# A change to a kernel

A Trainium2 kernel in raw Bass. Each change is traced through the code before it is run; then its result is given, and at the end why.

## The inputs

From the reference program:

~~~python
D_MODEL = 1024
BATCH = 1
SEQ = 512
DEPTH = 2
N_MIXERS = 2
N_Q_HEADS = 16
N_KV_HEADS = 2
HEAD_DIM = 64
QKV_DIM = (N_Q_HEADS + 2 * N_KV_HEADS) * HEAD_DIM
WINDOW = 128
ATTN_BLOCK = 128
N_REL_BUCKETS = 32
REL_MAX_DISTANCE = 128
CONV_DIM = D_MODEL
CONV_WIDTH = 3
N_GROUPS = 4
EXPERTS_PER_GROUP = 8
N_EXPERTS = N_GROUPS * EXPERTS_PER_GROUP
TOP_K_IN_GROUP = 2
EXPERT_FF = 512
MOE_BLOCK = 128
RMS_EPS = 1e-5
N_ATTN_LAYERS = (DEPTH + 1) // 2
N_CONV_LAYERS = DEPTH // 2
kernel_name = "hybrid_swa_shortconv_hmoe"
_drawn_inputs = setup_inputs
def setup_inputs(seed: int = 0) -> dict:
    key = jax.random.key(seed)
    ks = jax.random.split(key, 24)
    f32 = jnp.float32
    nrm = lambda k, shape, s: (jax.random.normal(k, shape, f32) * s)
    D = D_MODEL
    return {
        "x": nrm(ks[0], (BATCH, SEQ, D), 1.0),
        "norm_mix": 1.0 + nrm(ks[1], (DEPTH, D), 0.02),
        "norm_ffn": 1.0 + nrm(ks[2], (DEPTH, D), 0.02),
        "final_norm": 1.0 + nrm(ks[3], (D,), 0.02),
        "rel_bias": nrm(ks[4], (N_REL_BUCKETS, N_Q_HEADS), 0.5),
        "attn_w_qkv": nrm(ks[5], (N_ATTN_LAYERS, D, QKV_DIM), D ** -0.5),
        "attn_b_qkv": nrm(ks[6], (N_ATTN_LAYERS, QKV_DIM), 0.02),
        "attn_w_o": nrm(ks[7], (N_ATTN_LAYERS, N_Q_HEADS * HEAD_DIM, D), (N_Q_HEADS * HEAD_DIM) ** -0.5),
        "attn_b_o": nrm(ks[8], (N_ATTN_LAYERS, D), 0.02),
        "attn_sinks": nrm(ks[9], (N_ATTN_LAYERS, N_Q_HEADS), 1.0),
        "conv_w_in": nrm(ks[10], (N_CONV_LAYERS, D, 3 * CONV_DIM), D ** -0.5),
        "conv_w": nrm(ks[11], (N_CONV_LAYERS, CONV_WIDTH, CONV_DIM), CONV_WIDTH ** -0.5),
        "conv_w_out": nrm(ks[12], (N_CONV_LAYERS, CONV_DIM, D), CONV_DIM ** -0.5),
        "moe_w_group": nrm(ks[13], (DEPTH, D, N_GROUPS), D ** -0.5),
        "moe_b_group": nrm(ks[14], (DEPTH, N_GROUPS), 0.01),
        "moe_w_expert": nrm(ks[15], (DEPTH, D, N_EXPERTS), D ** -0.5),
        "moe_b_expert": nrm(ks[16], (DEPTH, N_EXPERTS), 0.01),
        "moe_w_gate_up": nrm(ks[17], (DEPTH, N_EXPERTS, D, 2 * EXPERT_FF), D ** -0.5),
        "moe_w_down": nrm(ks[18], (DEPTH, N_EXPERTS, EXPERT_FF, D), EXPERT_FF ** -0.5),
    }
def setup_inputs(seed=0):
    import zlib
    import numpy as np
    out = dict(_drawn_inputs(seed))
    spreads = {}
    factors = {}
    for name, (base, spread) in spreads.items():
        noise = np.random.default_rng([zlib.crc32(name.encode()), seed]).standard_normal(out[name].shape)
        drawn = base * np.exp(spread * noise) if base else spread * noise
        out[name] = __import__('jax').numpy.asarray(drawn.astype(out[name].dtype))
    for name, factor in factors.items():
        out[name] = (out[name] * factor).astype(out[name].dtype)
    return out
~~~

## The kernel

This version passes the check below. Parts that the changes do not touch are left out, as marked.

~~~python
from contextlib import ExitStack
import concourse.bass as bass
from concourse import mybir
P = 128
F32R = mybir.dt.float32r
F32 = mybir.dt.float32
I32 = mybir.dt.int32
U32 = mybir.dt.uint32
ALU = mybir.AluOpType
ACT = mybir.ActivationFunctionType
X = mybir.AxisListType.X
BLOCK = 64
BIG_SLOTS = 2
SMALL_SLOTS = 2
RMS_EPS = 1e-5
MASKED = -1e30
# ... lines 17 to 23 stand in the diff
    import numpy as np
    exact = BUCKETS // 2
    d = np.arange(WINDOW)
# ... lines 27 to 30 left out
def build_trunk(nc, x, norm_mix, norm_ffn, final_norm, rel_bias, w_qkv, b_qkv, w_o, b_o, sinks,
                w_in, conv_w, w_out, w_group, b_group, w_expert, b_expert, w_gate_up, w_down, out):
    _, T, D = x.shape
    TT, DT = T // P, D // P
    L, E = w_gate_up.shape[0], w_gate_up.shape[1]
    FF = w_down.shape[2]
    FT = FF // P
    NG = w_group.shape[2]
    EG = E // NG
    H = sinks.shape[1]
    HD = 64
    KV = (w_qkv.shape[2] - H * HD) // (2 * HD)
    HG = H // KV
    GP = 8
    NR = GP + E
    ROUNDS = T // BLOCK
    HALF = D // 2
    PAIRS = E // 2
    LAST_CUTS = 4
    NONE = 2 * T
    with ExitStack() as ctx:
        def sb(name, shape, dt=F32):
            return ctx.enter_context(nc.sbuf_tensor(name, shape, dt))
        def sem(name):
            return ctx.enter_context(nc.semaphore(name))
        ctx.enter_context(nc.allow_non_contiguous_dma(reason="small parameters, once"))
        shared = {"big": [P, BIG_SLOTS, DT, D],
                  "small": [P, SMALL_SLOTS, FT, D],
                  "xr": [P, TT, D],
                  "xt": [P, DT, T],
                  "arena": [P, ARENA]}
        with ExitStack() as first:
            plain = {k: first.enter_context(nc.sbuf_tensor(k, shape, F32)) for k, shape in shared.items()}
        rounded = {k: sb(k + "_parts", shape, F32R) for k, shape in shared.items()}
        big, small, xr, xt, arena = (plain[k] for k in shared)
        h = sb("h", [P, TT, D])
        gain = sb("gain", [P, D])
        ident = sb("ident", [P, P])
        upper = sb("upper", [P, P])
        ones = sb("ones", [P, P])
        iota = sb("iota", [P, BLOCK])
        base = sb("base", [P, TT])
        wr = sb("wr", [P, DT, NR])
        br = sb("br", [P, NR])
        eps = sb("eps", [P, 1])
        warm = sb("warm", [P, 1])
        ss = sb("ss", [P, TT])
        rstd = sb("rstd", [P, TT])
        rank = sb("rank", [P, TT, E])
# ... lines 80 to 92 stand in the diff
                    n *= s
                a = arena[:, self.at:self.at + n]
                self.at += n
                assert self.at <= ARENA, self.at
# ... lines 97 to 101 left out
        cut = Carve()
        bias = cut(KV, HG, 2 * P)
        scores = cut(2, HG, 2 * P)
        probsT = cut(HG, 2, P)
        bo = cut(D)
        keys = cut(KV, T)
        values = cut(TT, KV * HD)
        bq = cut(DT + 2)
        bk = bq[:, DT:DT + 1]
        bv = bq[:, DT + 1:DT + 2]
        sink = cut(KV, HG)
        peak = cut(3, HG)
        sums = cut(3, HG)
        sink_e = cut(3, HG)
        rden = cut(3, HG)
        valuesT = probsT.rearrange("p a b c -> p (a b c)")[:, 0:T]
        early_small = scores.rearrange("p a b c -> p (a b c)")
        toe = early_small[:, 0:3 * P]
# ... lines 120 to 126 stand in the diff
        def parts(a):
            return bass.AP(tensor=rounded[a.tensor.name], offset=a.offset, ap=[list(x) for x in a.ap])
# ... lines 129 to 152 stand in the diff
        x_in = [sem(f"x_in{t}") for t in range(TT)]
        rows_done = sem("rows_done")
        consts_ready = sem("consts_ready")
# ... lines 156 to 160 left out
        dve_step = sem("dve_step")
# ... lines 162 to 179 left out
        squares = sem("squares")
# ... lines 181 to 185 left out
        xt_ps = sem("xt_ps")
# ... lines 187 to 209 left out
        oT_ready = sem("oT_ready")
        mix_ps = sem("mix_ps")
        mix_used = sem("mix_used")
# ... lines 213 to 232 stand in the diff
                self.hid_ready = sem(f"hid_ready_{tag}")
                self.turned = sem(f"turned_{tag}")
                self.hidT_ready = sem(f"hidT_ready_{tag}")
                self.down_done = sem(f"down_done_{tag}")
                self.row_ready = [sem(f"row_ready{j}_{tag}") for j in range(2)]
                self.scattered = [sem(f"scattered{j}_{tag}") for j in range(2)]
        main = [Stage(f"m{l}") for l in range(L)]
        over = [Stage(f"o{l}") for l in range(L)]
# ... lines 241 to 243 left out
        QC = D // QUARTERS
        BIG_EXPERT = [2, 2 + E + QUARTERS + 1]
        BIG_CONV = 2 + E
# ... lines 247 to 251 left out
        def down_slot(odd, j):
            return (late.rearrange("p a b c -> p (a b) c"), xt[:].rearrange("p (a b) c -> p a (b c)", a=FT))[j] \
# ... lines 254 to 270 left out
        CONV_W = DT * 3 * P
# ... lines 272 to 276 left out
        def out_weights(k):
            at = 2 * CONV_W + k * D if k < 2 else (k - 2) * D
# ... lines 279 to 284 left out
        def _(sp):
            def load_big(n, src, dst):
                sp.dma_start(dst, src).then_inc(big_in[big_slot(n)], 16)
            def load_experts_over(l):
                sp.wait_ge(route_ready, l + 1)
                most = sp.value_load(fullest[0:1, 0:1], min_val=0, max_val=T)
                with sp.If(most > BLOCK):
                    with sp.Fori(1, ROUNDS) as r:
                        with sp.If(most > r * BLOCK):
                            with sp.Fori(0, PAIRS) as i:
                                sp.wait_ge(over[l].selected, r * PAIRS + i + (1 - PAIRS))
# ... lines 296 to 301 left out
                            sp.wait_ge(over[l].down_done, r * E)
# ... lines 303 to 354 left out
            sp.dma_start(sink_row, sinks[0:1, :].to_broadcast([P, H])).then_inc(attn_in, 16)
            load_big(0, w_qkv[0, :, 0:H * HD].rearrange("(k p) n -> p k n", p=P), big[:, 0])
            sp.dma_start(bo, b_o[0:1, :].to_broadcast([P, D])).then_inc(bo_in, 16)
# ... lines 358 to 368 left out
            sp.dma_start(br[:, 0:NG], b_group[0:1, :].to_broadcast([P, NG])).then_inc(router_in[0], 16)
            sp.dma_start(br[:, GP:NR], b_expert[0:1, :].to_broadcast([P, E])).then_inc(router_in[0], 16)
            load_experts(0, [(pT_ps, 4 * TT * KV), (mix_ps, 2 * TT)], [(mix_ps, 2 * TT), (mix_ps, 2 * TT)])
            load_experts_over(0)
            for q in range(QUARTERS):
# ... lines 374 to 378 left out
                if q < BIG_SLOTS:
                    sp.wait_ge(main[0].gu_done, E - BIG_SLOTS + q + 1)
# ... lines 381 to 392 left out
            for t in range(TT):
                sp.wait_ge(xr_ready, 4 * TT + t + 1)
                sp.dma_start(out[0, t * P:(t + 1) * P, :], xr[:, t, :]).then_inc(out_done, 16)
            sp.wait_ge(out_done, 16 * TT)
        @block.gpsimd
        def _(pool):
            nc.gpsimd.memset(eps[:], RMS_EPS).then_inc(eps_ready, 1)
            nc.gpsimd.memset(ident[:], 0.0).then_inc(pool_step, 1)
# ... lines 401 to 414 left out
            for v in range(2):
                cols = slice(v * KV * HD, (v + 1) * KV * HD)
                nc.gpsimd.tensor_copy(parts(high[:, :, cols]), w[:, :, cols]).then_inc(kv_high, 1)
                pool.wait_ge(kv_high, v + 1)
                nc.gpsimd.tensor_tensor(parts(w[:, :, cols]), w[:, :, cols], parts(high[:, :, cols]), ALU.subtract)\
# ... lines 420 to 426 left out
            for k in range(DT):
                w, high = mix_weights(k)
                nc.gpsimd.tensor_copy(parts(high), w).then_inc(wo_high, 1)
                pool.wait_ge(wo_high, k + 1)
                nc.gpsimd.tensor_tensor(parts(w), w, parts(high), ALU.subtract).then_inc(wo_split, 1)
            def scatter(S, l, j, i):
                pool.wait_ge(S.row_ready[j], i + 1)
                pool.sem_inc(pool_mark, 1)
                nc.gpsimd.indirect_dma_start(
                    out=rows_dram[l], out_offset=bass.IndirectOffsetOnAxis(ap=where[:, j:j + 1], axis=0),
                    in_=y_rows[:, j, :], in_offset=None,
# ... lines 438 to 443 stand in the diff
                pool.wait_ge(route_ready, l + 1)
                most = pool.value_load(fullest[0:1, 0:1], min_val=0, max_val=T)
                with pool.If(most > BLOCK):
                    with pool.Fori(1, ROUNDS) as r:
                        with pool.If(most > r * BLOCK):
                            with pool.Fori(0, PAIRS) as i:
                                for j in range(2):
                                    scatter(over[l], l, j, r * PAIRS + i - PAIRS)
                                for j in range(2):
                                    pool.wait_ge(over[l].scattered[j], (r * PAIRS + i + (1 - PAIRS)) * 16)
# ... lines 454 to 463 left out
        def _(act):
            def load_gain(i):
                src = [norm_mix[0:1, :], norm_ffn[0:1, :], norm_mix[1:2, :], norm_ffn[1:2, :],
                       final_norm.rearrange("(a d) -> a d", a=1)][i]
                act.dma_start(gain[:], src.to_broadcast([P, D])).then_inc(gain_in, 16)
            def load_router(l):
                act.dma_start(wr[:, :, 0:NG], w_group[l].rearrange("(p k) n -> p k n", p=P)).then_inc(router_in[l], 16)
                act.dma_start(wr[:, :, GP:NR], w_expert[l].rearrange("(p k) n -> p k n", p=P)).then_inc(router_in[l], 16)
                act.dma_start(br[:, 0:NG], b_group[l:l + 1, :].to_broadcast([P, NG])).then_inc(router_in[l], 16)
                act.dma_start(br[:, GP:NR], b_expert[l:l + 1, :].to_broadcast([P, E])).then_inc(router_in[l], 16)
            def root(i, t):
                if i == 0:
                    act.wait_ge(x_in[t], 16)
                elif i % 2 == 1:
# ... lines 478 to 484 stand in the diff
                nc.scalar.activation(rstd[:, t:t + 1], ss[:, t:t + 1], ACT.Sqrt,
                                     bias=eps[:], scale=1.0 / D).then_inc(root_ready, 1)
            def take_turned(i, t):
                if i in (0, 2):
                    if i == 2 and t == 0:
                        act.wait_ge(h_ready, 2)
                    for half in range(2):
                        act.wait_ge(xt_ps, 8 * i + 2 * t + half + 1)
                        nc.scalar.activation(parts(xt[:, 4 * half:4 * half + 4, t * P:(t + 1) * P]),
                                             ps[(2 * t + half) % 4][:].rearrange("p (a b) -> p a b", b=P), ACT.Copy)\
                            .then_inc(xt_high, 1)
                    return
# ... lines 497 to 502 stand in the diff
                    if t >= 1 and i < 4:
                        take_turned(i, t - 1)
# ... lines 505 to 510 stand in the diff
            act.wait_ge(eps_ready, 1)
            nc.scalar.activation(warm[:], eps[:], ACT.Sqrt)
            def split_high(w, high):
                nc.scalar.activation(parts(high), w, ACT.Copy).then_inc(w_high, 1)
# ... lines 515 to 521 left out
            nc.scalar.activation(keys[HD:P, 0, :], keys[0:HD, 0, :], ACT.Copy)
            nc.scalar.activation(keys[0:HD, 1, :], keys[HD:P, 1, :], ACT.Copy).then_inc(keys_ready, 1)
            def att_exp(u):
# ... lines 525 to 528 left out
                for k in range(HG):
                    nc.scalar.activation(unit_scores[b][:, k, 0:hi], unit_scores[b][:, k, 0:hi], ACT.Exp,
                                         bias=peak[:, b, k:k + 1], accum_out=sums[:, b, k:k + 1])\
                        .then_inc(probs_ready, 1)
            def att_scale(u):
# ... lines 534 to 536 left out
                for k in range(HG // 2, HG):
                    nc.scalar.activation(unit_scores[b][:, k, 0:hi], unit_scores[b][:, k, 0:hi], ACT.Copy,
                                         scale=rden[:, b, k:k + 1]).then_inc(scaled_act, 1)
            def att_turn(u):
                for f in range(4):
                    act.wait_ge(pT_ps, 4 * u + f + 1)
                    nc.scalar.activation(probsT[:, 2 * f:2 * f + 2],
                                         turned_bank(u, f)[:].rearrange("p (a c q) -> p a c q", a=2, c=2),
                                         ACT.Copy).then_inc(pT_ready, 1)
            def att_take_out(u):
                n, g = u // KV, u % KV
                act.wait_ge(o_ps, u + 1)
                nc.scalar.activation(parts(xt[:, 4 * g:4 * g + 4, n * P:(n + 1) * P]),
                                     ps[6][:].rearrange("p (a b) -> p a b", b=P), ACT.Copy).then_inc(oT_high, 1)
# ... lines 551 to 559 left out
            att_take_out(U - 1)
            def router(l):
                act.wait_ge(shift_ready, 2 * l + 1)
# ... lines 563 to 574 stand in the diff
            def take_hidden(S, n, j):
                act.wait_ge(S.turned, n + 1)
                nc.scalar.activation(hidT[:, j], ps[4 + j][:, 0:FT * BLOCK].rearrange("p (a b) -> p a b", a=FT),
                                     ACT.Copy).then_inc(S.hidT_ready, 1)
# ... lines 579 to 590 stand in the diff
                pair(S, PAIRS - 1, last=True)
                act.wait_ge(route_ready, l + 1)
                most = act.value_load(fullest[0:1, 0:1], min_val=0, max_val=T)
                with act.If(most > BLOCK):
                    with act.Fori(1, ROUNDS) as r:
# ... lines 596 to 601 stand in the diff
                            act.nop()
                        act.nop()
                    act.nop()
                with act.Else():
                    act.nop()
# ... lines 607 to 612 stand in the diff
                    act.wait_ge(conv_in[q % 2], 16 * 3 * (q // 2 + 1))
                if j >= 2:
                    act.wait_ge(gates_ps, j - 1)
# ... lines 616 to 628 left out
            for j in range(DT):
# ... lines 630 to 632 left out
                nc.scalar.activation(c_gate[:, j % 2, :], ps[3 * (j % 2) + 1][:], ACT.Copy).then_inc(c_ready, 1)
# ... lines 634 to 637 left out
                    split_out(range(5))
                if j == DT - 1:
                    split_out(range(5, DT))
# ... lines 641 to 646 stand in the diff
            def turn_tile(i, t):
                pe.wait_ge(xr_ready, TT * i + t + 1)
                for half in range(2):
# ... lines 650 to 652 left out
                    for a in range(4):
                        d = half * 4 + a
                        mm = nc.tensor.transpose(ps[f % 4][:, a * P:(a + 1) * P],
                                                 xr[:, t, d * P:(d + 1) * P], ident[:])
                    mm.then_inc(xt_ps, 1)
# ... lines 658 to 663 left out
            def split_product(bank, left, left_low, right, right_low, start, stop):
                for a, b in ((left, right), (left, right_low), (left_low, right)):
                    mm = nc.tensor.matmul(bank, parts(a), parts(b), start=start and a is left and b is right,
                                          stop=stop and a is left_low)
                return mm
# ... lines 669 to 671 left out
            nc.tensor.transpose(ps[6][0:H, 0:BUCKETS], rel[0:BUCKETS, :], ident[0:BUCKETS, 0:BUCKETS])
# ... lines 673 to 676 left out
            for v in range(2):
                pe.wait_ge(kv_split, v + 1)
                cols = slice(v * KV * HD, (v + 1) * KV * HD)
                for k in range(DT):
                    mm = split_product(ps[4 + v][:], high[:, k, cols], w[:, k, cols], xt[:, k, :], xt_low[:, k],
                                       k == 0, k == DT - 1)
                mm.then_inc(qk_ps, 1)
            for j in range(DT):
# ... lines 685 to 687 left out
                for k in range(DT):
                    mm = split_product(ps[4 + j % 2][:], high[:, k, :], w[:, k, :], xt[:, k, :], xt_low[:, k],
                                       k == 0, k == DT - 1)
                mm.then_inc(qk_ps, 1)
                if j == 1:
                    for t in range(TT):
                        mm = nc.tensor.transpose(ps[7][:, t * P:(t + 1) * P], valuesT[:, t * P:(t + 1) * P], ident[:])
                    mm.then_inc(values_ps, 1)
            U = TT * KV
            def att_scores(u):
                n, g = u // KV, u % KV
                hi = 1 if n == 0 else 2
                for hh in range(HG):
# ... lines 701 to 706 left out
                    mm = nc.tensor.matmul(ps[bank][:, col:col + hi * P],
# ... lines 708 to 710 left out
                    if hh % 4 == 3:
                        mm.then_inc(score_ps, 1)
            def att_turn(u):
                n = u // KV
                for f in range(4):
# ... lines 716 to 721 left out
                    for a in range(2):
                        for c in range(2):
                            if n == 0 and c == 1:
                                continue
                            mm = nc.tensor.transpose(turned_bank(u, f)[:, (2 * a + c) * P:(2 * a + c + 1) * P],
                                                     unit_scores[u % 3][:, 2 * f + a, c * P:(c + 1) * P], ident[:])
                    mm.then_inc(pT_ps, 1)
            def att_out(u):
# ... lines 730 to 733 left out
                last = 0 if n == 0 else 1
                for c in range(last + 1):
                    for half in range(2):
                        mm = nc.tensor.matmul(ps[6][half * HD:(half + 1) * HD, :],
# ... lines 738 to 740 left out
                mm.then_inc(o_ps, 1)
# ... lines 742 to 751 left out
            def logits(l, t):
# ... lines 753 to 756 left out
                for d in range(DT):
                    mm = nc.tensor.matmul(ps[4][:, t * NR:(t + 1) * NR], xt[:, d, t * P:(t + 1) * P], wr[:, d, :],
                                          start=(d == 0), stop=(d == DT - 1))
                mm.then_inc(logits_ps, 1)
            def project(first, i, product):
                for t in range(TT):
                    for ks in ([range(5), range(5, DT)] if t == 0 else [range(DT)]):
                        for half in range(2):
# ... lines 765 to 767 left out
                            for k in ks:
                                mm = product(ps[6 + f % 2][:], t, half, k)
                            if k == DT - 1:
                                mm.then_inc(mix_ps, 1)
# ... lines 772 to 778 left out
            def attention_product(bank, t, half, k):
# ... lines 780 to 782 left out
                cols = slice(half * HALF, (half + 1) * HALF)
# ... lines 784 to 787 left out
            def router(l):
                pe.wait_ge(mask_ready, l + 1)
                ranks = ps[5][:, 0:TT * E].rearrange("p (t e) -> p t e", e=E)
                nc.tensor.matmul(ranks[:, 0:TT], upper[:], rt[:, :, 224:256], start=True, stop=False)
                for t in range(TT - 1):
                    mm = nc.tensor.matmul(ranks[:, t + 1:TT], ones[:],
                                          rt[:, t:t + 1, 224:256].to_broadcast([P, TT - 1 - t, E]),
                                          start=False, stop=(t == TT - 2))
# ... lines 796 to 811 stand in the diff
                    if cuts and k % (DT // LAST_CUTS) == 0:
                        pe.wait_ge(cuts[k * LAST_CUTS // DT], 16)
                    for half in range(2):
                        mm = nc.tensor.matmul(ps[2 + j][half * BLOCK:(half + 1) * BLOCK, :],
                                              xg[:, k, j * BLOCK:(j + 1) * BLOCK], w[:, k, half * FF:(half + 1) * FF],
                                              start=(k == 0), stop=(k == DT - 1))
                mm.then_inc(S.gu_done, 1)
            def turn_hidden(S, n, j):
                pe.wait_ge(S.hid_ready, n + 1)
                pe.sem_inc(pe_mark, 1)
                for k in range(FT):
                    mm = nc.tensor.transpose(ps[4 + j][:, k * BLOCK:(k + 1) * BLOCK],
                                             hid[BLOCK:P, j, k * P:(k + 1) * P], ident[BLOCK:P, BLOCK:P])
                mm.then_inc(S.turned, 1)
            def down(S, n, j, w):
                pe.wait_ge(S.hidT_ready, n + 1)
                for k in range(FT):
                    for half in range(2):
                        mm = nc.tensor.matmul(ps[6 + j][half * BLOCK:(half + 1) * BLOCK, :], hidT[:, j, k, :],
                                              w[:, k, half * HALF:(half + 1) * HALF],
                                              start=(k == 0), stop=(k == FT - 1))
                mm.then_inc(S.down_done, 1)
# ... lines 834 to 844 stand in the diff
                def finish(m, odd, j):
                    down_loaded(pe, l, m, odd, j)
                    down(S, (m * 2 + odd) * 2 + j, j, down_slot(odd, j))
                def pair(m, odd):
                    i = m * 2 + odd
                    up(i, 0)
# ... lines 851 to 859 stand in the diff
                    pair(m, 1)
                    pair(m + 1, 0)
# ... lines 862 to 867 left out
                pe.wait_ge(route_ready, l + 1)
                most = pe.value_load(fullest[0:1, 0:1], min_val=0, max_val=T)
                with pe.If(most > BLOCK):
                    with pe.Fori(1, ROUNDS) as r:
# ... lines 872 to 879 stand in the diff
                                    gate_up(over[l], j, big[:, j])
                                for j in range(2):
                                    turn_hidden(over[l], q * 2 + j, j)
                                    down(over[l], q * 2 + j, j, small[:, j])
# ... lines 884 to 892 left out
            for j in range(DT):
# ... lines 894 to 897 left out
                for g in range(3):
                    for k in range(DT):
                        mm = split_product(ps[3 * (j % 2) + g][:], high[:, 3 * k + g, :], w[:, 3 * k + g, :],
                                           xt[:, k, :], xt_low[:, k], k == 0, k == DT - 1)
                mm.then_inc(gates_ps, 1)
# ... lines 903 to 915 left out
        def _(dve):
            steps = [0]
            V = nc.vector
            def step(ins):
                ins.then_inc(dve_step, 1)
                steps[0] += 1
                dve.wait_ge(dve_step, steps[0])
# ... lines 923 to 933 left out
            def take_turned(i, t):
# ... lines 935 to 942 left out
                dve.wait_ge(xt_ps, 8 * i + 2 * t + 2)
# ... lines 944 to 961 left out
            for b, lo, hi in bucket_bounds():
                x0, x1 = P - 1 + lo, P + hi
                ins = V.tensor_copy(toe[0:H, x0:x1], ps[6][0:H, b:b + 1].to_broadcast([H, x1 - x0]))
            ins.then_inc(toe_ready, 1)
# ... lines 966 to 968 left out
            def split_low(n, w, high):
                dve.wait_ge(w_high, n + 1)
                V.tensor_tensor(parts(w), w, parts(high), ALU.subtract).then_inc(w_split, 1)
# ... lines 972 to 974 left out
            for g in range(KV):
                half = slice(g * HD, (g + 1) * HD)
                ins = V.tensor_scalar(backwards(keys[half, g, :]), ps[4][half, :], bk[half, :], None, ALU.add)
            ins.then_inc(qk_ready, 1)
# ... lines 979 to 991 left out
            def att_bias(u):
# ... lines 993 to 996 left out
                for hh in range(HG):
# ... lines 998 to 1000 left out
                    ins = V.tensor_tensor_reduce(unit_scores[b][:, k, 0:hi], ps[k // 2][:, (k % 2) * 2 * P:(k % 2) * 2 * P + hi],
                                                 bias[:, g, k, 0:hi], 1.0, PAD, ALU.add, ALU.max, peak[:, b, k:k + 1])
                    ins.then_inc(score_ready, 1)
# ... lines 1004 to 1021 left out
            def att_take_out(u):
                n, g = u // KV, u % KV
                dve.wait_ge(oT_high, u + 1)
                V.tensor_tensor(parts(xt_low[:, 4 * g:4 * g + 4, n]), ps[6][:].rearrange("p (a b) -> p a b", b=P),
                                parts(xt[:, 4 * g:4 * g + 4, n * P:(n + 1) * P]), ALU.subtract).then_inc(oT_ready, 1)
# ... lines 1027 to 1054 left out
            def router(l):
# ... lines 1056 to 1072 left out
                for t in range(TT):
                    ins = V.max(gm[:, t, :], gp[:, t, :])
# ... lines 1075 to 1077 left out
                V.tensor_tensor(eg, lg[:, :, 0:NG], gm[:, :, 0:1].to_broadcast([P, TT, NG]),
                                ALU.subtract).then_inc(shift_ready, 1)
                dve.wait_ge(shift_ready, 2 * l + 1)
                step(V.tensor_copy(gi, idx[:, :, 0:1]))
                step(V.tensor_tensor(og, iota[:, 0:NG].unsqueeze(1).to_broadcast([P, TT, NG]),
                                     gi.to_broadcast([P, TT, NG]), ALU.is_equal))
                step(V.tensor_tensor(prod.rearrange("p t (g j) -> p t g j", g=NG),
                                     lg[:, :, GP:NR].rearrange("p t (g j) -> p t g j", g=NG),
                                     og.unsqueeze(3).to_broadcast([P, TT, NG, EG]), ALU.mult))
                step(V.tensor_reduce(ig, prod.rearrange("p t (g j) -> p t j g", g=NG), X, ALU.add))
                for t in range(TT):
                    ins = V.max(em[:, t, :], ig[:, t, :])
                step(ins)
                for t in range(TT):
                    V.max_index(idx[:, t, :], em[:, t, :], ig[:, t, :])
                V.tensor_tensor(p2, em[:, :, 1:2], em[:, :, 0:1], ALU.subtract).then_inc(shift_ready, 1)
                dve.wait_ge(shift_ready, 2 * l + 2)
                step(V.tensor_copy(rt[:, :, 29:31], idx[:, :, 0:2]))
                step(V.scalar_tensor_tensor(out=rt[:, :, 29:31], in0=gi.to_broadcast([P, TT, 2]), scalar=float(EG),
                                            in1=rt[:, :, 29:31], op0=ALU.mult, op1=ALU.add))
                V.tensor_tensor(m2, io, i2.to_broadcast([P, TT, E]), ALU.is_equal)
                step(V.tensor_tensor(m12, io, i1.to_broadcast([P, TT, E]), ALU.is_equal))
                V.tensor_tensor(m12, m12, m2, ALU.add).then_inc(mask_ready, 1)
                dve.wait_ge(mask_ready, l + 1)
                V.scalar_tensor_tensor(out=dest[:], in0=m2, scalar=-float(T),
                                       in1=base[:].unsqueeze(2).to_broadcast([P, TT, E]), op0=ALU.mult, op1=ALU.add)
                dve.wait_ge(exp_ready, 2 * l + 2)
                step(V.tensor_reduce(gs, eg, X, ALU.add))
# ... lines 1106 to 1126 stand in the diff
                                silu[BLOCK:P, j, :].rearrange("q (p k) -> q p k", p=P),
# ... lines 1128 to 1134 stand in the diff
                    for c in range(2):
                        ins = V.tensor_scalar(where_f[c * BLOCK:(c + 1) * BLOCK, j:j + 1],
                                              ps[4][j * BLOCK:(j + 1) * BLOCK, j:j + 1], -2.0, float(2 * NONE + c),
                                              ALU.mult, ALU.add)
                ins.then_inc(S.where_ready, 1)
            def take_rows(S, n, i, j, free=None):
                dve.wait_ge(S.down_done, n + 1)
                if j == 0:
                    dve.wait_ge(S.where_ready, i + 1)
                    if free is not None:
# ... lines 1145 to 1148 left out
            def experts(l):
                S = main[l]
                find_rows(S, 0)
                def pair(i, free, last=False):
                    if not last:
# ... lines 1154 to 1157 left out
                    if not last:
# ... lines 1159 to 1164 left out
                dve.wait_ge(route_ready, l + 1)
                most = dve.value_load(fullest[0:1, 0:1], min_val=0, max_val=T)
                with dve.If(most > BLOCK):
                    for j in range(2):
                        dve.wait_ge(S.scattered[j], 16 * PAIRS)
                    with dve.Fori(1, ROUNDS) as r:
                        with dve.If(most > r * BLOCK):
                            V.tensor_scalar(rank[:], rank[:], -float(BLOCK), None, ALU.add).then_inc(round_ready[l], 1)
                            dve.wait_ge(round_ready[l], r)
                            dve.sem_inc(dve_mark, 1)
                            with dve.Fori(0, PAIRS) as i:
# ... lines 1176 to 1182 left out
                                for j in range(2):
                                    dve.wait_ge(over[l].scattered[j], (q + 1) * 16)
# ... lines 1185 to 1196 left out
            for b in range(2):
                ins = V.memset(z[:, b, 0:2], 0.0)
            step(ins)
            dve.wait_ge(router_in[1], 16 * 7)
            for j in range(DT):
# ... lines 1202 to 1211 left out
                V.tensor_tensor(parts(gated_low[:, j, :]), conv, parts(gated[:, j, :]), ALU.subtract).then_inc(conv_ready, 1)
# ... lines 1213 to 1240 left out
~~~

## The check

Each version is built for the chip and then run in the instruction-level simulator with its race detector on. The run must end, and the outputs must be finite and agree with the reference within bounds. A version can fail by a data race, a semaphore race, a deadlock, NaN or inf, wrong values, a read of memory that it has not written, or a refusal by the build. The simulator fills memory that was never written with NaN and refuses most reads of bytes that still belong to an earlier tile.

## Change 1, to the kernel above

~~~diff
--- before.py
+++ after.py
@@ -17,7 +17,7 @@
 PAD = -3e38
 WINDOW = 128
 BUCKETS = 32
-ARENA = 13056
+ARENA = 13328
 MAX_DIST = 128
 def bucket_bounds():
     import math
@@ -80,13 +80,14 @@
         dest = sb("dest", [P, TT, E])
         gate1 = sb("gate1", [P, TT])
         gate2 = sb("gate2", [P, TT])
+        most_f = sb("most_f", [P, 1])
         fullest = sb("fullest", [P, 1], I32)
         ps = [ctx.enter_context(nc.psum_tensor(f"ps{i}", [P, 512], F32)) for i in range(8)]
         toeplitz = nc.dram_tensor("toeplitz", [H, 3 * P], F32, kind="Internal").ap()
         rows_dram = [nc.dram_tensor(f"rows{l}", [2 * NONE, HALF], F32, kind="Internal").ap() for l in range(L)]
         class Carve:
-            def __init__(self):
-                self.at = 0
+            def __init__(self, at=0):
+                self.at = at
             def __call__(self, *shape):
                 n = 1
                 for s in shape:
@@ -120,7 +121,7 @@
         rel = early_small[:, 3 * P:3 * P + H]
         b_rows = early_small[:, 4 * P:5 * P]
         sink_row = early_small[:, 5 * P:5 * P + H]
-        squared = keys.rearrange("p a b -> p (a b)")
+        squares_at = keys.rearrange("p a b -> p (a b)")
         def backwards(a):
             *lead, (step, n) = [list(x) for x in a.ap]
             return bass.AP(tensor=a.tensor, offset=a.offset + (n - 1) * step, ap=[*lead, [-step, n]])
@@ -129,24 +130,28 @@
         xt_low = xr[:].rearrange("p t (d c) -> p d t c", c=P)
         spare = small[:].rearrange("p s a b -> p (s a b)")
         cut = Carve()
+        gated = cut(DT, T)
+        gated_low = cut(DT, T)
+        behind = cut.at
         c_gate = cut(2, T)
         z = cut(2, T + 2)
         conv = cut(T)
-        gated = cut(DT, T)
-        gated_low = cut(DT, T)
         cw = cut(3, DT)
         cut = Carve()
+        late = cut(2, 2, D)
         rt = cut(TT, 256)
-        sel = cut(TT, 2, BLOCK)
-        dcol = cut(TT, 2)
         xg = cut(DT, 2 * BLOCK)
         silu = cut(2, FF)
-        hid = cut(2, FF)
         hidT = cut(2, FT, BLOCK)
+        sel = cut(TT, 2, BLOCK)
+        assert cut.at == behind
+        x_high = cut(TT, D)
         y_rows = cut(2, HALF)
+        dcol = cut(TT, 2)
         where_f = cut(2)
         where = cut(2).bitcast(I32)
-        late = cut(2, 2, D)
+        picked = rt.rearrange("p t c -> p (t c)")
+        hid = gain[:].rearrange("p (j f) -> p j f", j=2)
         early = xt[:].rearrange("p (a k b) c -> p a k (b c)", a=2, k=2)
         stage = [early[:, 0], early[:, 1], late[:, 0], late[:, 1]]
         assert L == 2 and T == 512 and D == 1024 and HG == 8 and KV == 2
@@ -213,20 +218,21 @@
         gates_ps = sem("gates_ps")
         c_ready = sem("c_ready")
         conv_ready = sem("conv_ready")
-        total_ps = sem("total_ps")
         logits_ps = sem("logits_ps")
         shift_ready = sem("shift_ready")
         exp_ready = sem("exp_ready")
         mask_ready = sem("mask_ready")
         rank_ps = sem("rank_ps")
         route_ready = sem("route_ready")
+        x_high_ready = sem("x_high_ready")
+        x_split = sem("x_split")
         rows_in = [sem(f"rows_in{t}") for t in range(TT)]
         out_done = sem("out_done")
         class Stage:
             def __init__(self, tag):
                 self.selected = sem(f"selected_{tag}")
                 self.gathered = sem(f"gathered_{tag}")
-                self.xg_ready = sem(f"xg_ready_{tag}")
+                self.rows_taken = sem(f"rows_taken_{tag}")
                 self.where_ready = sem(f"where_ready_{tag}")
                 self.gu_done = sem(f"gu_done_{tag}")
                 self.silu_ready = sem(f"silu_ready_{tag}")
@@ -438,6 +444,11 @@
                     bounds_check=2 * NONE - 1, oob_is_err=False).then_inc(S.scattered[j], 16)
             for l in range(L):
                 S = main[l]
+                for t in range(TT):
+                    pool.wait_ge(x_high_ready, TT * l + t + 1)
+                    pool.wait_ge(xt_ps, 8 * (2 * l + 1) + 2 * t + 2)
+                    nc.gpsimd.tensor_tensor(parts(xr[:, t, :]), xr[:, t, :], parts(x_high[:, t]), ALU.subtract)\
+                        .then_inc(x_split, 1)
                 with pool.Fori(0, PAIRS) as i:
                     for j in range(2):
                         scatter(S, l, j, i)
@@ -478,7 +489,8 @@
                     act.wait_ge(mix_used, TT * (i - 1) + 2 * t + 2)
                 else:
                     act.wait_ge(h_ready, TT * (i // 2 - 1) + t + 1)
-                nc.scalar.activation(squared, h[:, t, :], ACT.Square, accum_out=ss[:, t:t + 1]).then_inc(squares, 1)
+                nc.scalar.activation(x_high[:, t] if i % 2 else squares_at, h[:, t, :], ACT.Square,
+                                     accum_out=ss[:, t:t + 1]).then_inc(squares, 1)
                 act.wait_ge(squares, TT * i + t + 1)
                 if i > 0:
                     act.wait_ge(xr_ready, TT * (i - 1) + t + 1)
@@ -497,6 +509,7 @@
                 act.wait_ge(xt_ps, 8 * i + 2 * t + 1)
                 nc.scalar.activation(xt[:, 0:4, t * P:(t + 1) * P],
                                      ps[2 * t % 4][:].rearrange("p (a b) -> p a b", b=P), ACT.Copy).then_inc(xt_even, 1)
+                nc.scalar.activation(parts(x_high[:, t]), xr[:, t, :], ACT.Copy).then_inc(x_high_ready, 1)
             def norm(i):
                 for t in range(TT):
                     root(i, t)
@@ -505,6 +518,7 @@
                 if i < 4:
                     take_turned(i, TT - 1)
                     act.wait_ge(xr_ready, TT * (i + 1))
+                if i in (0, 2):
                     load_gain(i + 1)
             load_gain(0)
             act.dma_start(rel[0:BUCKETS, :], rel_bias).then_inc(rel_in, 16)
@@ -563,12 +577,17 @@
                 nc.scalar.activation(rt[:, :, 16:20], rt[:, :, 16:20], ACT.Exp).then_inc(exp_ready, 1)
                 act.wait_ge(shift_ready, 2 * l + 2)
                 nc.scalar.activation(rt[:, :, 20:21], rt[:, :, 20:21], ACT.Exp).then_inc(exp_ready, 1)
+            def take_picked(S, i):
+                act.wait_ge(S.gathered, i * 2 + 1)
+                for half in range(2):
+                    ins = nc.scalar.activation(picked[:, half * HALF:(half + 1) * HALF], ps[half][:], ACT.Copy)
+                ins.then_inc(S.rows_taken, 1)
             def take(S, i):
-                act.wait_ge(S.gathered, i + 1)
+                act.wait_ge(S.gathered, i * 2 + 2)
                 for half in range(2):
                     ins = nc.scalar.activation(xg[:, 4 * half:4 * half + 4, :],
                                                ps[half][:].rearrange("p (a b) -> p a b", a=4), ACT.Copy)
-                ins.then_inc(S.xg_ready, 1)
+                ins.then_inc(S.rows_taken, 1)
             def swish(S, n, j):
                 act.wait_ge(S.gu_done, n + 1)
                 nc.scalar.activation(silu[BLOCK:P, j, :], ps[2 + j][0:BLOCK, :], ACT.Silu).then_inc(S.silu_ready, 1)
@@ -579,12 +598,15 @@
             def pair(S, i, last=False):
                 for j in range(2):
                     swish(S, i * 2 + j, j)
-                for j in range(2):
-                    take_hidden(S, i * 2 + j, j)
+                take_hidden(S, i * 2, 0)
+                if not last:
+                    take_picked(S, i + 1)
+                take_hidden(S, i * 2 + 1, 1)
                 if not last:
                     take(S, i + 1)
             def experts(l):
                 S = main[l]
+                take_picked(S, 0)
                 take(S, 0)
                 with act.Fori(0, PAIRS - 1) as i:
                     pair(S, i)
@@ -596,6 +618,7 @@
                         with act.If(most > r * BLOCK):
                             with act.Fori(0, PAIRS) as i:
                                 q = r * PAIRS + i - PAIRS
+                                take_picked(over[l], q)
                                 take(over[l], q)
                                 pair(over[l], q, last=True)
                         with act.Else():
@@ -607,6 +630,7 @@
             norm(1)
             router(0)
             experts(0)
+            load_gain(2)
             def split_conv(j):
                 if j * P % QC == 0:
                     q = j * P // QC
@@ -641,6 +665,7 @@
             norm(3)
             router(1)
             experts(1)
+            load_gain(4)
             norm(4)
         @block.tensor
         def _(pe):
@@ -796,16 +821,24 @@
                 mm.then_inc(rank_ps, 1)
                 for t in range(TT):
                     mm = nc.tensor.matmul(ps[7][:, 0:E], ones[:], rt[:, t, 224:256], start=(t == 0), stop=(t == TT - 1))
-                mm.then_inc(total_ps, 1)
-            def gather(S, i):
+                mm.then_inc(rank_ps, 1)
+            def pick(S, i):
                 pe.wait_ge(S.selected, i + 1)
+                for t in range(TT):
+                    for x in (x_high, xr):
+                        for half in range(2):
+                            mm = nc.tensor.matmul(ps[half][:], parts(sel[:, t].rearrange("p j s -> p (j s)")),
+                                                  parts(x[:, t, half * HALF:(half + 1) * HALF]),
+                                                  start=(t == 0 and x is x_high), stop=(t == TT - 1 and x is xr))
+                mm.then_inc(S.gathered, 1)
+            def turn_picked(S, i):
+                for t in range(TT):
+                    nc.tensor.matmul(ps[4][:, 0:2], parts(sel[:, t].rearrange("p j s -> p (j s)")), parts(dcol[:, t, :]),
+                                     start=(t == 0), stop=(t == TT - 1))
+                pe.wait_ge(S.rows_taken, i * 2 + 1)
                 for d in range(DT):
-                    for t in range(TT):
-                        mm = nc.tensor.matmul(ps[d // 4][:, (d % 4) * P:(d % 4 + 1) * P], xr[:, t, d * P:(d + 1) * P],
-                                              sel[:, t, :, :], start=(t == 0), stop=(t == TT - 1))
-                for t in range(TT):
-                    mm = nc.tensor.matmul(ps[4][:, 0:2], sel[:, t, :, :], dcol[:, t, :],
-                                          start=(t == 0), stop=(t == TT - 1))
+                    mm = nc.tensor.transpose(ps[d // 4][:, (d % 4) * P:(d % 4 + 1) * P],
+                                             picked[:, d * P:(d + 1) * P], ident[:])
                 mm.then_inc(S.gathered, 1)
             def gate_up(S, j, w, cuts=None):
                 for k in range(DT):
@@ -834,11 +867,13 @@
             def experts(l):
                 S = main[l]
                 b0 = BIG_EXPERT[l]
-                gather(S, 0)
+                pe.wait_ge(x_split, TT * (l + 1))
+                pick(S, 0)
+                turn_picked(S, 0)
                 def up(i, j):
                     big_loaded(pe, b0 + j, i)
                     if j == 0:
-                        pe.wait_ge(S.xg_ready, i + 1)
+                        pe.wait_ge(S.rows_taken, i * 2 + 2)
                     gate_up(S, j, big[:, big_slot(b0 + j)])
                 def turn(m, odd, j):
                     turn_hidden(S, (m * 2 + odd) * 2 + j, j)
@@ -851,9 +886,10 @@
                     up(i, 1)
                     pe.wait_ge(S.where_ready, i + 1)
                     turn(m, odd, 0)
+                    pick(S, i + 1)
                     finish(m, odd, 0)
                     turn(m, odd, 1)
-                    gather(S, i + 1)
+                    turn_picked(S, i + 1)
                     finish(m, odd, 1)
                 pair(0, 0)
                 with pe.Fori(0, PAIRS // 2 - 1) as m:
@@ -872,8 +908,9 @@
                         with pe.If(most > r * BLOCK):
                             with pe.Fori(0, PAIRS) as i:
                                 q = r * PAIRS + i - PAIRS
-                                gather(over[l], q)
-                                pe.wait_ge(over[l].xg_ready, q + 1)
+                                pick(over[l], q)
+                                turn_picked(over[l], q)
+                                pe.wait_ge(over[l].rows_taken, q * 2 + 2)
                                 pe.wait_ge(over[l].where_ready, q + 1)
                                 pe.wait_ge(over_in[l], (r * PAIRS + i + (1 - PAIRS)) * 64)
                                 for j in range(2):
@@ -1106,21 +1143,21 @@
                 step(V.scalar_tensor_tensor(out=s2, in0=p2, scalar=1.0, in1=gs, op0=ALU.add, op1=ALU.mult))
                 step(V.reciprocal(gate1[:].unsqueeze(2), s2))
                 V.tensor_tensor(gate2[:].unsqueeze(2), gate1[:].unsqueeze(2), p2, ALU.mult)
-                dve.wait_ge(rank_ps, l + 1)
+                dve.wait_ge(rank_ps, 2 * l + 1)
                 step(V.scalar_tensor_tensor(out=rank[:], in0=ps[5][:, 0:TT * E].rearrange("p (t e) -> p t e", t=TT),
                                             scalar=1.0, in1=m12, op0=ALU.add, op1=ALU.mult))
                 step(V.tensor_scalar(rank[:], rank[:], -1.0, None, ALU.add))
                 select(main[l], slice(0, 2))
-                dve.wait_ge(total_ps, l + 1)
-                V.tensor_reduce(rt[:, 0, 130:131], ps[7][:, 0:E], X, ALU.max).then_inc(dve_step, 1)
+                dve.wait_ge(rank_ps, 2 * l + 2)
+                V.tensor_reduce(most_f[:], ps[7][:, 0:E], X, ALU.max).then_inc(dve_step, 1)
                 steps[0] += 1
                 dve.wait_ge(dve_step, steps[0])
-                V.tensor_copy(fullest[:], rt[:, 0, 130:131]).then_inc(route_ready, 1)
+                V.tensor_copy(fullest[:], most_f[:]).then_inc(route_ready, 1)
             def select(S, pair_at):
                 ranks = rank[:, :, pair_at]
-                V.tensor_tensor(sel, iota[:].unsqueeze(1).unsqueeze(1).to_broadcast([P, TT, 2, BLOCK]),
+                V.tensor_tensor(parts(sel), iota[:].unsqueeze(1).unsqueeze(1).to_broadcast([P, TT, 2, BLOCK]),
                                 ranks.unsqueeze(3).to_broadcast([P, TT, 2, BLOCK]), ALU.is_equal)
-                V.tensor_copy(dcol, dest[:, :, pair_at]).then_inc(S.selected, 1)
+                V.tensor_copy(parts(dcol), dest[:, :, pair_at]).then_inc(S.selected, 1)
             def hidden(S, n, j):
                 dve.wait_ge(S.silu_ready, n + 1)
                 V.tensor_tensor(hid[BLOCK:P, j, :].rearrange("q (k p) -> q p k", p=P),
@@ -1128,7 +1165,7 @@
                                 ps[2 + j][BLOCK:P, :].rearrange("q (p k) -> q p k", p=P), ALU.mult)\
                     .then_inc(S.hid_ready, 1)
             def find_rows(S, i, taken=None):
-                dve.wait_ge(S.gathered, i + 1)
+                dve.wait_ge(S.gathered, i * 2 + 2)
                 if taken is not None:
                     dve.wait_ge(S.row_ready[0], taken)
                 for j in range(2):
~~~

### Trace

1. Hunks in order.
   - ARENA goes from 13056 to 13328.
   - `most_f` is added, and Carve gains a start offset.
   - `squared` becomes `squares_at`.
   - The conv carve now puts `gated` and `gated_low` first. The expert carve is re-ordered and gains `x_high`; `picked` aliases `rt`, and `hid` aliases `gain`.
   - Semaphores: `total_ps` and `xg_ready` go; `x_high_ready`, `x_split` and `rows_taken` come.
   - Pool subtracts `x_high` from `xr` in place.
   - ACT: odd norms square into `x_high`; there is a new rounded copy and `take_picked`; the gain loads move.
   - PE: `gather` becomes `pick` (float32r, banks 0 and 1) plus `turn_picked` (bank 4, then transposes into 0 and 1).
   - DVE: `rank_ps` counts double, `sel` and `dcol` are written rounded, and `find_rows` waits for `i * 2 + 2`.

2. Arena sums. Conv: 4096 + 4096 = 8192 = `behind`, then 1024 + 1028 + 512 + 24 = 10780. Experts: late 4096, rt 5120, xg 6144, silu 7168, hidT 7680, sel 8192, so `assert cut.at == behind` holds. Then x_high 12288, y_rows 13312, dcol 13320, where_f 13322, where 13324, which is at most 13328.

3. SBUF per partition in bytes: big 65536, small 32768, xr, xt and h 49152, arena 53312, gain 4096, three squares 1536, iota 256, wr 1280, br 160, rank and dest 1024, and about 100 of small ones. That is about 209220, against about 208 KiB. Small padding still fits.

4. Does `x_high` land on live attention data? The attention carve has probsT at 8192..10240, bo at 10240..11264 and keys at 11264..12288. Root(1, 0) waits `mix_used` >= 2, which follows mix_ps and so every attention product; probsT and keys are dead. `x_high[:, 2]` is exactly bo, and root(1, 2) writes it after `mix_used` >= 6, before tile 3 is necessarily taken. If DVE reads bo at each evacuation, this races. Those lines (1027 to 1054) are left out. In the passing layout, late spans 6156..10252 and touches bo's first 12 columns; the printed waits handed to `load_experts` are on `pT_ps` and `mix_ps`, not `mix_used`. That hints at bo being consumed earlier, without proving it. The printed lines show no late bo read, so this stays a residual doubt.

5. At norm 3, x_high covers c_gate, z, conv and cw (8192..10780). Root(3, 0) waits `mix_used` >= 10. The first tile's product needs every k, hence every `conv_ready` product, so DVE is finished with them. At layer 0's end, c_gate and z are written again after norm 2, whose roots wait `h_ready`, later than the expert work. cw stays at 10756, now inside x_high[:, 2]; its load is left out. DVE's `router_in[1], 16*7` appears to count it with the layer-1 router weights; its position relative to the last pick cannot be seen.

6. Splitting `xr`. ACT's Square writes x_high[:, t] and ACT waits `squares`; then `parts(x_high[:, t])` is written from xr after `xt_ps` >= 8i + 2t + 1, which follows PE's `xr_ready` wait. Pool waits `x_high_ready` TT*l + t + 1 and `xt_ps` 8(2l + 1) + 2t + 2: for l=0, t=0 that is 10, both halves transposed; for l=1, t=3 it is 32, the last transpose. Both earlier readers of xr are closed before the in-place write. Pool touches only SBUF. PE waits `x_split` 4, then 8. Each Pool core reads only its own partitions, so no cross-core read arises.

7. `pick` legality. sel, dcol, x_high and xr are all written through `parts` before float32r reads. sel is 0 or 1. dcol carries integers bounded by about NONE = 1024 judging by `where_f = -2*v + 2*NONE + c`; the Trainium skill does not give float32r's precision, but this kernel's split scheme relies on a useful high part, and 1024 needs few bits. x arrives as rounded high plus rounded residue, so rows keep nearly full precision. `start` is true only at t=0 with x_high, once for each of banks 0 and 1; the two open groups are in different banks.

8. Does transposing preserve the old layout? pick yields [slot, feature]; slot is j*64 + s through `p j s -> p (j s)`. The transposes give bank d//4, column block d%4, partition feature, just as before; `take` splits them into xg[:, d, slot].

9. Counts of `gathered`: pick(0) gives 1, turn_picked(0) gives 2. take_picked(0) waits 1, take(0) waits 2, and find_rows(0) waits 2. `rows_taken` gives 1 then 2; turn_picked waits 2i + 1 and up waits 2i + 2. Middle pair i=5: pick(6) overwrites banks 0 and 1 after up(5, 0) waited 12, so take(5) has read them. turn_picked(6) waits 13, take_picked(6)'s increment. Overflow rounds use the same values with q.

10. Deadlock? ACT pair(i): two swishes, take_hidden 0, take_picked(i+1), take_hidden 1, take(i+1). PE: two ups, turn 0, pick(i+1), down 0, turn 1, turn_picked, down 1. pick needs nothing of ACT beyond earlier steps; take_picked follows it; down 0's `hidT_ready` was given before. No cycle appears. Pick does need `selected` i+2 sooner than gather did; DVE's hidden 1154 to 1157 begin under `if not last`, ahead of the later guarded block, and seem to hold the selection.

11. Bank 4: turn_picked writes columns 0:2 after turn_hidden 0 used the bank. down 0 waited `hidT_ready`, so ACT's read is over. DVE reads the destinations before `where_ready`, which PE awaits before the next turn 0. For turn_picked(0), the logits were read before `selected`.

12. `picked` over `rt`: take_picked(0) writes after gathered 1. PE's rank and total matmuls, which read rt 224:256, precede pick and complete in issue order. DVE's router reads precede `selected`. The one later DVE use, rt 130:131, is now `most_f`. The next write of picked follows gathered 2i + 2, after the transposes.

13. `hid` over `gain`: DVE reads gain in norm 1 before writing hid. `load_gain(2)` moved behind experts(0), where ACT has waited the last `turned`, overflow included, so PE's reads are done. load_gain(4) is likewise after experts(1); loads 1 and 3 stay in norms 0 and 2. Five loads run in order, so `gain_in` counts keep.

14. `late` moves to 0..4096: at layer 0 that is bias, dead before the projections; at layer 1 it is gated, while the old late already overlapped gated. The exact load waits are left out. `rank_ps` 2l + 1 and 2l + 2 match two PE increments a layer, so the removed `total_ps` wait is replaced.

15. Forecast: a pass. The riskiest new access is Square into x_high[:, 2] over bo; the printed line nearest to closing it is `act.wait_ge(mix_used, TT * (i - 1) + 2 * t + 2)`, which covers it only if bo is consumed before the last tile. Should a fault exist, a data race there, or on cw, would be met first.

Verdict before the run: it passes the check (chance of passing: 74 in 100).

### Result

The version passed the check. It also gave the right result on a Trainium2 chip.

## Why change 1 passed

A near version read memory that it had not written, or went out of bounds:

~~~text
RuntimeError: Attempt to read data for sbuf tensor arena (id: 10) accessed memory that's potentially conflicting with
  - arena_parts (line 53, 
~~~

From that version to this one:

~~~diff
--- before.py
+++ after.py
@@ -834,5 +834,5 @@
             def turn_picked(S, i):
                 for t in range(TT):
-                    nc.tensor.matmul(ps[4][:, 0:2], sel[:, t, :, :], dcol[:, t, :],
+                    nc.tensor.matmul(ps[4][:, 0:2], parts(sel[:, t].rearrange("p j s -> p (j s)")), parts(dcol[:, t, :]),
                                      start=(t == 0), stop=(t == TT - 1))
                 pe.wait_ge(S.rows_taken, i * 2 + 1)
@@ -1158,5 +1158,5 @@
                 V.tensor_tensor(parts(sel), iota[:].unsqueeze(1).unsqueeze(1).to_broadcast([P, TT, 2, BLOCK]),
                                 ranks.unsqueeze(3).to_broadcast([P, TT, 2, BLOCK]), ALU.is_equal)
-                V.tensor_copy(dcol, dest[:, :, pair_at]).then_inc(S.selected, 1)
+                V.tensor_copy(parts(dcol), dest[:, :, pair_at]).then_inc(S.selected, 1)
             def hidden(S, n, j):
                 dve.wait_ge(S.silu_ready, n + 1)
~~~

The change writes `sel` through `parts`, so those bytes belong to the tensor `arena_parts`. PE reads `sel` twice: in `pick`, and in the bank 4 product of `turn_picked`. The second was the easy place to break. It is kept right by `parts(sel[:, t].rearrange("p j s -> p (j s)")), parts(dcol[:, t, :])`.

The near version differs only there and in the write of `dcol`. It read `sel[:, t, :, :]` plainly, under the name `arena`, after `V.tensor_tensor(parts(sel), ...)`. Its message reports a read of `arena` that potentially conflicts with `arena_parts`. The message is cut short, so `sel` as the operand is likely rather than named. `dcol` was then written and read plainly, which agrees with itself; this version moves both its write and its read to `parts`.

The rule comes from the message and the code, not from a skill page: `plain` and `rounded` are two tensors over the same bytes, and in the simulator most reads must use the name under which the bytes were last written. Before the change, `sel` was written and read plainly.

The other rounded buffers keep the rule. Pool reads `xr` plainly before it writes `parts(xr[:, t, :])`, and `pick` reads `parts(x[...])`. `picked` is written and read plainly. The near version on a chip: not run.

The trace in hindsight. Step 7 came nearest to deciding it: `sel`, `dcol`, `x_high` and `xr` are written through `parts` before the float32r reads. It covered the dtype side and did not ask whether any plain read of those bytes remained, which is what broke the near version. Recounted: carve end 13324 of 13328, SBUF about 209216 bytes, `xt_ps` targets 10 and 32, `rows_taken` 13 for `turn_picked(6)`. The pass in the simulator settles there the doubts of steps 4 and 5, about `bo` and `cw` under `x_high`. Steps 4, 5, 10 and 14 rested partly on lines left out.

To carry over. When a change moves a buffer's write to a second tensor name over the same bytes, list every later read of that buffer, small side products included, and check that each uses the new name.
